# A change to a kernel

A Trainium2 kernel in raw Bass. Each change is traced through the code before it is run; then its result is given, and at the end why.

## The inputs

From the reference program:

~~~python
D_MODEL = 2048
BATCH = 1
SEQ = 128
DEPTH = 1
DEC_BATCH = 1
DEC_SEQ = 512
PAST_LEN = 256
GRID_W = 64
N_HEADS = 16
Q_LORA = 512
KV_LORA = 256
D_NOPE = 128
D_ROPE = 64
D_V = 128
ROPE_FREQS = D_ROPE // 4
ROPE_BASE = 10000.0
Q_BLOCK = 128
GM_WIDTH = 2048
GM_GROUPS = 8
GM_GC = GM_WIDTH // GM_GROUPS
CHUNK = 128
N_EXPERTS = 16
D_FF_EXPERT = D_MODEL // 2
EC_FACTOR = 2
IN_SPLITS = (Q_LORA, KV_LORA, D_ROPE, GM_WIDTH, GM_WIDTH, D_MODEL, D_MODEL)
IN_WIDTH = sum(IN_SPLITS)
EPS = 1e-6
kernel_name = "hybrid_mla_gmlp_ec_diffusion_step"
_drawn_inputs = setup_inputs
def setup_inputs(seed: int = 0) -> dict:
    key = jax.random.key(seed)
    ks = jax.random.split(key, 32)
    f = jnp.float32
    nrm = lambda k, shape, s: jax.random.normal(k, shape, f) * s
    L, D, H = DEPTH, D_MODEL, N_HEADS
    return {
        'x_prompt': nrm(ks[0], (BATCH, SEQ, D), 1.0),
        'x_sample': nrm(ks[1], (DEC_BATCH, DEC_SEQ, D), 1.0),
        'c': nrm(ks[2], (DEC_BATCH, D), 1.0),
        'cache_ckv': nrm(ks[3], (DEC_BATCH, L, PAST_LEN, KV_LORA), 1.0),
        'cache_krope': nrm(ks[4], (DEC_BATCH, L, PAST_LEN, D_ROPE), 1.0),
        'c_ctx': nrm(ks[5], (D,), 1.0),
        'g_attn': 1.0 + nrm(ks[6], (L, D), 0.02),
        'g_ffn': 1.0 + nrm(ks[7], (L, D), 0.02),
        'w_ada': nrm(ks[8], (L, D, 6 * D), 0.5 * D ** -0.5),
        'b_ada': nrm(ks[9], (L, 6 * D), 0.02),
        'w_in': nrm(ks[10], (L, D, IN_WIDTH), D ** -0.5),
        'g_qa': 1.0 + nrm(ks[11], (L, Q_LORA), 0.02),
        'w_qb': nrm(ks[12], (L, Q_LORA, H * (D_NOPE + D_ROPE)), Q_LORA ** -0.5),
        'g_kv': 1.0 + nrm(ks[13], (L, KV_LORA), 0.02),
        'w_uk': nrm(ks[14], (L, KV_LORA, H, D_NOPE), KV_LORA ** -0.5),
        'w_uv': nrm(ks[15], (L, KV_LORA, H, D_V), KV_LORA ** -0.5),
        'w_o_mla': nrm(ks[16], (L, H * D_V, D), (H * D_V) ** -0.5),
        'g_sgu': 1.0 + nrm(ks[17], (L, GM_WIDTH), 0.02),
        'w_s': nrm(ks[18], (L, GM_GROUPS, CHUNK, CHUNK), CHUNK ** -0.5),
        'b_s': 1.0 + nrm(ks[19], (L, GM_GROUPS, CHUNK), 0.02),
        'w_o_gm': nrm(ks[20], (L, GM_WIDTH, D), GM_WIDTH ** -0.5),
        'w_out': nrm(ks[21], (L, D, D), D ** -0.5),
        'w_router': nrm(ks[22], (L, D, N_EXPERTS), D ** -0.5),
        'w_e1': nrm(ks[23], (L, N_EXPERTS, D, D_FF_EXPERT), D ** -0.5),
        'w_e3': nrm(ks[24], (L, N_EXPERTS, D, D_FF_EXPERT), D ** -0.5),
        'w_e2': nrm(ks[25], (L, N_EXPERTS, D_FF_EXPERT, D), D_FF_EXPERT ** -0.5),
        'g_final': 1.0 + nrm(ks[26], (D,), 0.02),
    }
def setup_inputs(seed=0):
    import zlib
    import numpy as np
    out = dict(_drawn_inputs(seed))
    spreads = {}
    factors = {'cache_ckv': 8.0,
     'cache_krope': 8.0,
     'g_attn': 2.893,
     'g_ffn': 8.0,
     'g_qa': 8.0,
     'w_qb': 2.703,
     'g_kv': 2.708,
     'w_uk': 3.105,
     'g_sgu': 8.0,
     'b_s': 8.0,
     'g_final': 2.896}
    for name, (base, spread) in spreads.items():
        noise = np.random.default_rng([zlib.crc32(name.encode()), seed]).standard_normal(out[name].shape)
        drawn = base * np.exp(spread * noise) if base else spread * noise
        out[name] = __import__('jax').numpy.asarray(drawn.astype(out[name].dtype))
    for name, factor in factors.items():
        out[name] = (out[name] * factor).astype(out[name].dtype)
    return out
~~~

## The kernel

This version passes the check below. Parts that the changes do not touch are left out, as marked.

~~~python
from contextlib import ExitStack
import numpy as np
import concourse.bass as bass
from concourse import mybir
ALU = mybir.AluOpType
ACT = mybir.ActivationFunctionType
AX = mybir.AxisListType
F32 = mybir.dt.float32
F32R = mybir.dt.float32r
U32 = mybir.dt.uint32
P = 128
D = 2048
KT = D // P
N_CTX, N_LAT = 128, 512
N_TOK = N_CTX + N_LAT
TT = N_TOK // P
N_PAST = 256
Q_LORA, KV_LORA, D_ROPE = 512, 256, 64
HEADS, D_NOPE, D_V = 16, 128, 128
# ... lines 20 to 27 left out
NC = 512
KG = 4
# ... lines 30 to 41 left out
        self.hi, self.split, self.used = sem(f"{name}_hi"), sem(f"{name}_split"), sem(f"{name}_used")
# ... lines 43 to 46 left out
    def new(self, name, shape, dtype):
        size = 4 * int(np.prod(shape[1:]))
        t = self.nc.alloc_sbuf_tensor_at(name, list(shape), dtype, offset=self.at)
        self.at += (size + 31) // 32 * 32
        assert self.at <= SBUF_TO, (name, self.at)
        return t
# ... lines 53 to 62 left out
def load_piece(sp, st, n, slot, dst, src):
    sp.wait_ge(st.split, n + 1)
    sp.dma_start(dst, src).then_inc(st.landed[slot], 16)
def piece_hi(act, st, n, slot, uses, dst, src):
    act.wait_ge(st.landed[slot], 16 * uses)
    act.wait_ge(st.used, n + 1)
    act.activation(dst, src, ACT.Copy).then_inc(st.hi, 1)
def piece_lo(dve, st, n, dst, src, hi):
    dve.wait_ge(st.hi, n + 1)
    dve.tensor_tensor(dst, src, hi.bitcast(F32), ALU.subtract).then_inc(st.split, 1)
def product(pe, out, x_hi, x_lo, w_hi, w_lo, first, last):
    pe.matmul(out, x_hi, w_hi, start=first, stop=False)
    pe.matmul(out, x_hi, w_lo, start=False, stop=False)
    return pe.matmul(out, x_lo, w_hi, start=False, stop=last)
# ... lines 77 to 99 left out
def phase_front(nc, M, I, W, O):
    m = Map(nc, M.phase_at)
    hT_at = m.at
    M.hT_hi = m.new("hT_hi", [P, KT, N_TOK], F32R)
    M.hT_lo = m.new("hT_lo", [P, KT, N_TOK], F32R)
    M.hT_end = m.at
    half = 4 * (KT // 2) * N_TOK
# ... lines 107 to 115 left out
    M.qk_at = m.at
# ... lines 117 to 131 left out
    M.qaT_hi, M.qaT_lo = (m.new(f"qaT_{h}", [P, KG, N_TOK], F32R) for h in ("hi", "lo"))
    m.at = kr_at
    M.krT_hi, M.krT_lo = (m.new(f"krT_{h}", [P, N_KEY], F32R) for h in ("hi", "lo"))
# ... lines 135 to 137 left out
    table = m.new("rope_rows_sb", [P, TT, 2 * D_ROPE], F32)
# ... lines 139 to 162 left out
    with ExitStack() as ctx:
# ... lines 164 to 181 left out
        q_sq, q_var, q_std, q_inv, q_hat, q_tr, q_hi, q_lo = (sem(f"q_{n}") for n in ("sq", "var", "std", "inv", "hat", "tr", "hi", "lo"))
        k_sq, k_var, k_std, k_inv, k_hat, k_tr, k_hi, k_lo = (sem(f"k_{n}") for n in ("sq", "var", "std", "inv", "hat", "tr", "hi", "lo"))
        rot_part, rot = sem("k_rot_part"), sem("k_rot")
# ... lines 185 to 239 left out
        def _(pool):
# ... lines 241 to 276 left out
            for dst, src in ((g_q[:], I["g_qa"].to_broadcast((P, Q_LORA))), (g_kv[:], I["g_kv"].to_broadcast((P, KV_LORA))),
                             (table[:], I["rope_rows"].rearrange("(t p) n -> p t n", p=P))):
                pool.dma_start(dst, src).then_inc(consts, 16)
# ... lines 280 to 287 left out
            pool.wait_ge(rot, 2)
# ... lines 289 to 317 left out
            for dst, src in ((M.qaT_hi, M.qaT_hi_d), (M.qaT_lo, M.qaT_lo_d), (M.krT_hi, M.kvT_hi_d[:, 2, :]), (M.krT_lo, M.kvT_lo_d[:, 2, :])):
                pool.dma_start(dst[:], src).then_inc(back_in, 16)
# ... lines 320 to 329 left out
        def _(act):
# ... lines 331 to 337 left out
            def turned(t):
                for q in range(2):
                    act.wait_ge(x_tr, 4 * t + q + 1)
                    act.activation(xT[:, 4 * q:4 * q + 4, bass.ts(t, P)], ps[q][:].rearrange("p (j n) -> p j n", j=4),
                                   ACT.Copy).then_inc(ev_act, 1)
            def rows(g):
# ... lines 344 to 346 left out
                act.activation(mod_rows[:], ps[5 + g % 2][:, 0:2 * P], ACT.Copy).then_inc(a_rows, 1)
            def modulated(g):
                for k in range(KG * g, KG * g + KG):
                    act.wait_ge(x_mod, 2 * k + 2)
                    act.activation(M.hT_hi[:, k, :], xT[:, k, :], ACT.Copy).then_inc(h_hi, 1)
            def dense_hi(n):
# ... lines 353 to 355 left out
                act.activation(w_piece(W.hi, n), draw[n % 2][:, 0:KG * WIDTH[n // KG]], ACT.Copy).then_inc(d_hi, 1)
# ... lines 357 to 373 left out
            def q_turned():
                for t in range(TT):
# ... lines 376 to 378 left out
                    act.activation(stg[t % 2][0][:], ps[6 + t % 2][:], ACT.Copy).then_inc(q_hi, 1)
            def k_turned():
                for t in range(KEYT):
# ... lines 382 to 390 left out
                    act.activation(stg[b][0][:, 0:3 * P], ps[6 + b][:, 0:3 * P] if t < TT else past[:, t - TT, :], ACT.Copy).then_inc(k_hi, 1)
            def gm_turned(i):
                for t in range(TT):
# ... lines 394 to 397 left out
                    act.activation(gmT[:, n % 2], ps[7][:].rearrange("p (j n) -> p j n", j=KG), ACT.Copy).then_inc(g_ev, 1)
# ... lines 399 to 405 left out
            act.activation(c_st[:, :, 0:2], csil[:].rearrange("p s t -> p t s"), ACT.Copy).then_inc(c_ok, 1)
# ... lines 407 to 435 left out
        def _(dve):
            def scaled(t):
                dve.wait_ge(x_sq, t + 1)
                dve.tensor_scalar(st[:, 1, t:t + 1], st[:, 0, t:t + 1], 1.0 / D, EPS, ALU.mult, ALU.add).then_inc(x_var, 1)
# ... lines 440 to 442 left out
                dve.tensor_scalar(x_row[t % 3][:], x_row[t % 3][:], st[:, 3, t:t + 1], None, ALU.mult).then_inc(x_hat, 1)
# ... lines 444 to 448 left out
            def columns(g):
                dve.wait_ge(a_tr, g + 1)
                turn = ps[7][:, 0:2 * P].rearrange("p (h s j r) -> p h s j r", h=2, s=2, j=2)[:, :, :, :, 0:2]
                for h in range(2):
                    dve.tensor_tensor(shift[:, g, h], turn[:, h, 0], b_sh[:, g, h], ALU.add).then_inc(mod_sc, 1)
                    dve.tensor_tensor(gain[:, g, h], turn[:, h, 1], b_sc[:, g, h], ALU.add).then_inc(mod_sc, 1)
                dve.wait_ge(mod_sc, 4 * g + 4)
                for h in range(2):
                    dve.scalar_tensor_tensor(gain[:, g, h], gain[:, g, h], 1.0, g_col[:, g, h], ALU.add, ALU.mult).then_inc(mod_ok, 1)
            def modulate(g):
                dve.wait_ge(mod_ok, 2 * g + 2)
                for k in range(KG):
                    h, j = k % 2, k // 2
                    for r, (a, b) in enumerate(((0, N_CTX), (N_CTX, N_TOK))):
                        part = xT[:, KG * g + k, a:b]
                        dve.tensor_scalar(part, part, gain[:, g, h, j, r:r + 1], shift[:, g, h, j, r:r + 1],
                                          ALU.mult, ALU.add).then_inc(x_mod, 1)
# ... lines 466 to 469 left out
            def dense_lo(n):
                w = KG * WIDTH[n // KG]
                dve.wait_ge(d_hi, n + 1)
                dve.tensor_tensor(w_piece(W.lo, n), draw[n % 2][:, 0:w], w_piece(W.hi, n).bitcast(F32), ALU.subtract).then_inc(d_split, 1)
# ... lines 474 to 485 left out
            def mod_rows2(b):
# ... lines 487 to 490 left out
                dve.tensor_tensor(row2[:], ps[5][:], bias2[:], ALU.add).then_inc(b_row, 1)
            def squares(done, n, src, dst):
                if n:
                    dve.wait_ge(done, n)
                dve.scalar_tensor_tensor(junk[:, 0:src.shape[-1]], src, 1.0, src, ALU.mult, ALU.mult, accum_out=dst).then_inc(done, 1)
# ... lines 496 to 499 left out
            def q_norm():
# ... lines 501 to 504 left out
                dve.tensor_scalar(qst[:, 1, :], qst[:, 0, :], 1.0 / Q_LORA, EPS, ALU.mult, ALU.add).then_inc(q_var, 1)
                dve.wait_ge(consts, 48)
                inverse(q_std, q_inv, qst)
                for t in range(TT):
                    dve.scalar_tensor_tensor(ev[:, t, :], ev[:, t, :], qst[:, 3, t:t + 1], g_q[:], ALU.mult, ALU.mult).then_inc(q_hat, 1)
# ... lines 510 to 513 left out
            def k_norm():
# ... lines 515 to 519 left out
                dve.tensor_scalar(kst[:, 1, :], kst[:, 0, :], 1.0 / KV_LORA, EPS, ALU.mult, ALU.add).then_inc(k_var, 1)
                raw = ev[:, :, KV_LORA:KVR]
                dve.tensor_tensor(kr_cos[:], raw, table[:, :, 0:D_ROPE], ALU.mult).then_inc(rot_part, 1)
                H = D_ROPE // 2
                for h in range(2):
                    dve.tensor_tensor(kr_sin[:, :, bass.ts(h, H)], raw[:, :, bass.ts(1 - h, H)], table[:, :, bass.ts(2 + h, H)],
                                      ALU.mult).then_inc(rot_part, 1)
                dve.wait_ge(rot_part, 3)
                for h in range(2):
                    dve.tensor_tensor(kr[:, :, bass.ts(h, D_ROPE)], kr_cos[:], kr_sin[:], ALU.add).then_inc(rot, 1)
                inverse(k_std, k_inv, kst)
                for t in range(TT):
                    dve.scalar_tensor_tensor(ev[:, t, 0:KV_LORA], ev[:, t, 0:KV_LORA], kst[:, 3, t:t + 1], g_kv[:],
                                             ALU.mult, ALU.mult).then_inc(k_hat, 1)
# ... lines 534 to 545 left out
            def gm_variance():
                dve.wait_ge(g_sq, 4 * TT)
                dve.tensor_tensor(gsum[:, 0:2, :], gsum[:, 0:2, :], gsum[:, 2:4, :], ALU.add).then_inc(g_sum, 1)
                dve.wait_ge(g_sum, 1)
                dve.tensor_tensor(gst[:, 0, :], gsum[:, 0, :], gsum[:, 1, :], ALU.add).then_inc(g_sum, 1)
                dve.wait_ge(g_sum, 2)
                dve.tensor_scalar(gst[:, 1, :], gst[:, 0, :], 1.0 / D, EPS, ALU.mult, ALU.add).then_inc(g_var, 1)
            def gv_norm(i):
# ... lines 554 to 556 left out
                for t in range(TT):
                    dve.scalar_tensor_tensor(gvs[:, t, :], gvs[:, t, :], gst[:, 3, t:t + 1], gg[:], ALU.mult, ALU.mult).then_inc(g_hat, 1)
            def gm_mixed(i):
                for t in range(TT):
                    dve.wait_ge(g_mm, TT * i + t + 1)
                    dve.wait_ge(acc_free, TT * (GU + i) + t + 1)
                    for h in range(2):
                        c = slice(h * GC, (h + 1) * GC)
                        ins = dve.scalar_tensor_tensor(ev[:, t, c], ps[6][:, c], b_col[:, 2 * i + h:2 * i + h + 1], ev[:, t, c], ALU.add, ALU.mult)
# ... lines 566 to 604 left out
        def _(pe):
# ... lines 606 to 632 left out
            def dense(c, g, t):
# ... lines 634 to 640 left out
                for j in range(KG):
                    k = KG * g + j
                    ins = product(pe, ps[t][:, 0:w], M.hT_hi[:, k, bass.ts(t, P)], M.hT_lo[:, k, bass.ts(t, P)],
                                  W.hi[:, n % 2, bass.ts(j, w)], W.lo[:, n % 2, bass.ts(j, w)], k == 0, k == KT - 1)
                if t == TT - 1:
                    ins.then_inc(d_used, 1)
                elif g == KG - 1:
# ... lines 648 to 667 left out
            def k_turn(t):
                pe.wait_ge(k_hat, t + 1)
                pe.wait_ge(rot, 2)
# ... lines 671 to 737 left out
                    if i % KT == KT - 1 and i < BLOCKS * KT:
                        sum_rows(i // KT)
HW_K, HW_V = 2 * D_NOPE, 2 * D_V
HW_N, HW_R = KG * D_NOPE, KG * 2 * D_ROPE
HW_ALL = HW_K + HW_N + HW_R + HW_V
def phase_heads(nc, M, I, W):
    m = Map(nc, W.at)
    raw = m.new("hw_raw", [P, 2, HW_ALL], F32)
    part_hi, part_lo = (m.new(f"hw_{h}", [P, 2, HW_K + HW_N + HW_R], F32R) for h in ("hi", "lo"))
    table = m.new("rope_cols_sb", [P, 2, N_TOK], F32)
    prob = [m.new(f"prob{b}", [P, LAT_KEYS], F32) for b in range(2)]
# ... lines 749 to 754 stand in the diff
    ckvT_hi, ckvT_lo = (m.new(f"ckvT_{h}", [P, 2, N_KEY], F32R) for h in ("hi", "lo"))
    two = lambda name, shape: [[m.new(f"{name}_{h}{b}", shape, F32R) for h in ("hi", "lo")] for b in range(2)]
    qn, kn, v = two("qn", [P, N_TOK]), two("kn", [P, N_KEY]), two("v", [P, KEYT, D_V])
    qr = [m.new(f"qr{b}", [P, N_TOK], F32R) for b in range(2)]
    pT = [m.new(f"pT_{h}", [P, LAT_KEYS // P, N_LAT], F32R) for h in ("hi", "lo")]
    pTc = [m.new(f"pTc_{h}", [P, N_CTX], F32R) for h in ("hi", "lo")]
    red = m.new("softmax_cols", [P, 4, 3], F32)
    assert m.at <= M.qk_at
    LT = N_LAT // P
    HALF = LAT_KEYS // 2
    with ExitStack() as ctx:
        sem = phase_semaphores(ctx, nc)
        pair = [ctx.enter_context(nc.psum_tensor(f"h_ps{b}", [P, 2, NC], F32)) for b in range(4)]
        raw_in = [sem("hw_in0"), sem("hw_in1")]
        w_hi, w_lo = sem("hw_hi_done"), sem("hw_lo_done")
        pq, pr, pk, pv = (sem(f"proj_{n}") for n in ("q", "rope", "k", "v"))
        rot_part, rot_sum, e_hi, e_lo = sem("rot_part"), sem("rot_sum"), sem("part_hi"), sem("part_lo")
        s_done, mx_ok, neg_ok, exp_ok, inv_ok, p_ok, t_done, pt_hi, pt_lo, o_done, o_ev = (
            sem(n) for n in ("s_done", "mx_ok", "neg_ok", "exp_ok", "inv_ok", "p_ok", "t_done", "pt_hi", "pt_lo", "o_done", "o_ev"))
# ... lines 774 to 780 left out
        def q_part(t, b):
            return t[:, b, HW_K:HW_K + HW_N].rearrange("p (j n) -> p j n", j=KG)
        def rope_part(t):
            return t[:, 0, HW_K + HW_N:HW_K + HW_N + HW_R].rearrange("p (j n) -> p j n", j=KG)
        def split_width(n):
            return HW_K + HW_N + (0 if n % 2 else HW_R)
        def own(n):
            return slice(D_ROPE * (n % 2), D_ROPE * (n % 2) + D_ROPE)
        def lat_scores(u):
            return pair[2 + u % 2][:, :, 0:HALF]
        def ctx_scores():
            return pair[2][:, 0, HALF:HALF + P]
        def cols(u):
            return slice(2 * (u % 2), 2 * (u % 2) + 1)
        @block.sync
        def _(sp):
            def load_head(n):
                if n >= 2:
                    sp.wait_ge(w_lo, n - 1)
# ... lines 800 to 802 left out
            sp.dma_start(table[:].rearrange("p a n -> p (a n)"), I["rope_cols"]).then_inc(tab_in, 16)
            sp.dma_start(ckvT[:, :, 0:N_TOK], M.ckvT_d).then_inc(kv_full, 16)
# ... lines 805 to 809 left out
            for a in range(HEADS):
                if a + 3 < HEADS:
                    load_head(a + 3)
                sp.wait_ge(o_ev, a + 1)
                sp.dma_start(M.oaT[bass.ts(a, D_V), :], o_sb[a % 2][:]).then_inc(o_out[a % 2], 16)
            for b in range(2):
                sp.wait_ge(o_out[b], 16 * (HEADS // 2))
        @block.gpsimd
        def _(pool):
            pool.dma_start(ckvT_hi[:], M.kvT_hi_d[:, 0:2, :]).then_inc(kv_in, 16)
            pool.dma_start(ckvT_lo[:], M.kvT_lo_d[:, 0:2, :]).then_inc(kv_in, 16)
            pool.wait_ge(kv_in, 32)
        @block.scalar
        def _(act):
            def weights(n):
                b = n % 2
# ... lines 826 to 839 stand in the diff
            def evac_v(n):
                act.wait_ge(pv, n + 1)
                act.activation(v[n % 2][0][:, 0:4, :], pair[1][:, 0, :].rearrange("p (t d) -> p t d", t=4), ACT.Copy)
                act.activation(v[n % 2][0][:, 4:KEYT, :], pair[1][:, 1, 0:(KEYT - 4) * P].rearrange("p (t d) -> p t d", d=P), ACT.Copy).then_inc(e_hi, 1)
            def exp(a, u):
                act.wait_ge(neg_ok, tile(a, u))
                if u == 0:
                    act.activation(prob_c[:], ctx_scores(), ACT.Exp, bias=red[:, 1, 1:2], scale=SM_SCALE, accum_out=red[:, 2, 1:2])
                act.activation(prob[u % 2][:].rearrange("p (c n) -> p c n", c=2), lat_scores(u), ACT.Exp, bias=red[:, 1, cols(u)],
                               scale=SM_SCALE, accum_out=red[:, 2, cols(u)]).then_inc(exp_ok, 1)
            def turn_hi(a, u):
                act.wait_ge(t_done, tile(a, u))
                if u == 0:
                    if a:
                        act.wait_ge(o_done, a)
                    act.activation(pTc[0][:], ctx_scores(), ACT.Copy)
                act.activation(pT[0][:, :, bass.ts(u, P)].rearrange("p (c k) q -> p c k q", c=2),
                               lat_scores(u).rearrange("p c (k q) -> p c k q", q=P), ACT.Copy).then_inc(pt_hi, 1)
            def evac_o(a):
# ... lines 859 to 861 left out
                act.activation(o_sb[a % 2][:, 0:N_CTX], pair[1][:, 1, 0:N_CTX], ACT.Copy)
                act.activation(o_sb[a % 2][:, N_CTX:], pair[1][:, 0, :], ACT.Copy).then_inc(o_ev, 1)
# ... lines 864 to 868 left out
            evac_v(0)
            for a in range(HEADS):
                ahead = a + 1 < HEADS
                if a:
                    turn_hi(a - 1, 3)
                exp(a, 0)
                if a + 2 < HEADS:
                    weights(a + 2)
                if ahead:
                    evac_qn(a + 1)
                if a:
# ... lines 880 to 888 stand in the diff
                turn_hi(a, 2)
                exp(a, 3)
                if ahead:
                    evac_v(a + 1)
            turn_hi(HEADS - 1, 3)
            evac_o(HEADS - 1)
        @block.vector
        def _(dve):
            lo = lambda out, src, hi: dve.tensor_tensor(out, src, hi.bitcast(F32), ALU.subtract)
            def weights(n):
                b = n % 2
                dve.wait_ge(w_hi, n + 1)
                w = slice(0, split_width(n))
                lo(part_lo[:, b, w], raw[:, b, w], part_hi[:, b, w]).then_inc(w_lo, 1)
            def evac_qn(n):
# ... lines 904 to 924 stand in the diff
                   kn[n % 2][0][:].rearrange("p (c n) -> p c n", c=2)).then_inc(e_lo, 1)
            def evac_v(n):
                dve.wait_ge(e_hi, 4 * n + 4)
                lo(v[n % 2][1][:, 0:4, :], pair[1][:, 0, :].rearrange("p (t d) -> p t d", t=4), v[n % 2][0][:, 0:4, :])
                lo(v[n % 2][1][:, 4:KEYT, :], pair[1][:, 1, 0:(KEYT - 4) * P].rearrange("p (t d) -> p t d", d=P),
                   v[n % 2][0][:, 4:KEYT, :]).then_inc(e_lo, 1)
            def top(a, u):
                dve.wait_ge(s_done, tile(a, u))
                n_mx = (LT + 1) * a + u + 2
                if u == 0:
                    dve.tensor_reduce(red[:, 0, 1:2], ctx_scores(), AX.X, ALU.max).then_inc(mx_ok, 1)
                dve.tensor_reduce(red[:, 0, cols(u)], lat_scores(u), AX.XY, ALU.max).then_inc(mx_ok, 1)
                dve.wait_ge(mx_ok, n_mx)
                both = slice(0, 2) if u == 0 else cols(u)
                dve.tensor_scalar(red[:, 1, both], red[:, 0, both], -SM_SCALE, None, ALU.mult).then_inc(neg_ok, 1)
            def divide(a, u):
                dve.wait_ge(exp_ok, tile(a, u))
                both = slice(0, 2) if u == 0 else cols(u)
                dve.reciprocal(red[:, 3, both], red[:, 2, both]).then_inc(inv_ok, 1)
                dve.wait_ge(inv_ok, tile(a, u))
                if u == 0:
                    dve.tensor_scalar(prob_c[:], prob_c[:], red[:, 3, 1:2], None, ALU.mult)
                dve.tensor_scalar(prob[u % 2][:], prob[u % 2][:], red[:, 3, cols(u)], None, ALU.mult).then_inc(p_ok, 1)
            def turn_lo(a, u):
                dve.wait_ge(pt_hi, tile(a, u))
                if u == 0:
                    lo(pTc[1][:], ctx_scores(), pTc[0][:])
                part = lambda h: pT[h][:, :, bass.ts(u, P)].rearrange("p (c k) q -> p c k q", c=2)
                lo(part(1), lat_scores(u).rearrange("p c (k q) -> p c k q", q=P), part(0)).then_inc(pt_lo, 1)
            weights(0)
            weights(1)
# ... lines 956 to 961 stand in the diff
            for a in range(HEADS):
                ahead = a + 1 < HEADS
                top(a, 0)
                if a:
                    turn_lo(a - 1, 3)
                divide(a, 0)
                if a + 2 < HEADS:
                    weights(a + 2)
                if ahead:
                    evac_qn(a + 1)
# ... lines 972 to 983 stand in the diff
                top(a, 3)
                turn_lo(a, 2)
                divide(a, 3)
                if ahead:
                    evac_v(a + 1)
# ... lines 989 to 1012 stand in the diff
                if n == 0:
                    pe.wait_ge(kv_in, 32)
                for half in range(2):
                    for k in range(2):
                        c = slice(half * N_KEY // 2, (half + 1) * N_KEY // 2)
                        ins = product(pe, pair[0][:, half, 0:N_KEY // 2], k_part(part_hi, b)[:, bass.ts(k, P)],
                                      k_part(part_lo, b)[:, bass.ts(k, P)], ckvT_hi[:, k, c], ckvT_lo[:, k, c],
                                      k == 0, k == 1)
# ... lines 1021 to 1033 stand in the diff
                    for k in range(2):
                        ins = pe.matmul(pair[1][:, t // 4, bass.ts(t % 4, P)], ckvT[:, k, bass.ts(t, P)],
                                        raw[:, b, split_width(n) + k * P:split_width(n) + (k + 1) * P], start=(k == 0), stop=(k == 1))
                ins.then_inc(pv, 1)
            def scores(a, u):
                b = a % 2
                if u == 0:
                    pe.wait_ge(e_lo, 4 * a + 3)
                    if a:
                        pe.wait_ge(pt_lo, tile(a - 1, 2))
                elif u == 1:
# ... lines 1045 to 1048 left out
                def one(out, rows, k0, k1):
                    product(pe, out, qn[b][0][:, rows], qn[b][1][:, rows], kn[b][0][:, k0:k1], kn[b][1][:, k0:k1], True, False)
                    pe.matmul(out, qr[b][:, rows], M.krT_hi[:, k0:k1], start=False, stop=False)
                    return pe.matmul(out, qr[b][:, rows], M.krT_lo[:, k0:k1], start=False, stop=True)
# ... lines 1053 to 1056 left out
                if u == 0:
                    ins = one(ctx_scores(), slice(0, P), 0, N_CTX)
                ins.then_inc(s_done, 1)
            def turn(a, u):
                pe.wait_ge(p_ok, tile(a, u))
                if u == 0:
                    pe.transpose(ctx_scores(), prob_c[:], M.ident[:])
                for k in range(LAT_KEYS // P):
                    ins = pe.transpose(pair[2 + u % 2][:, k // 3, bass.ts(k % 3, P)], prob[u % 2][:, bass.ts(k, P)], M.ident[:])
                ins.then_inc(t_done, 1)
            def mix(a):
                b = a % 2
                pe.wait_ge(e_lo, 4 * a + 8 if a + 1 < HEADS else 4 * a + 4)
                pe.wait_ge(pt_lo, tile(a, 3))
                product(pe, pair[1][:, 1, 0:N_CTX], v[b][0][:, 0, :], v[b][1][:, 0, :], pTc[0][:], pTc[1][:], True, True)
                for k in range(LAT_KEYS // P):
# ... lines 1073 to 1080 stand in the diff
                ahead = a + 1 < HEADS
                scores(a, 0)
# ... lines 1083 to 1095 stand in the diff
                    proj_k(a + 1)
                scores(a, 3)
                turn(a, 2)
                if ahead:
                    proj_v(a + 1)
            turn(HEADS - 1, 3)
            mix(HEADS - 1)
def phase_projects(nc, M, I, W):
    m = Map(nc, M.phase_at)
    x_hi, x_lo = (m.new(f"xT_{h}", [P, KT, N_TOK], F32R) for h in ("hi", "lo"))
    x_raw = m.new("xT_raw", [P, 2, KG, N_TOK], F32)
# ... lines 1107 to 1111 left out
    GM, MLA, OUT = range(3)
# ... lines 1113 to 1116 left out
    with ExitStack() as ctx:
        new = phase_semaphores(ctx, nc)
# ... lines 1119 to 1171 left out
        def _(pool):
# ... lines 1173 to 1185 left out
            for c in range(3 * N_CH):
                s, i = c // N_CH, c % N_CH
                for t in range(TT):
# ... lines 1189 to 1194 left out
                    elif s != MLA:
                        dst = M.ma if s == GM else M.xn
                        pool.dma_start(tile(dst, t, i), side[:, t, :]).then_inc(stored[t], 16)
# ... lines 1198 to 1211 left out
        def _(act):
            def weights(n):
# ... lines 1214 to 1216 left out
                act.activation(W.hi[:, n % 2, :], stage(n), ACT.Copy).then_inc(w_h, 1)
            def x_part(s, g):
                act.wait_ge(x_in[g % 2], 16 * (x_at(s, g) // 2 + 1))
                wait_free_group(act, s, g)
                act.activation(x_hi[:, KG * g:KG * g + KG, :], x_raw[:, g % 2], ACT.Copy).then_inc(x_h, 1)
            def back(i):
                for t in range(TT):
# ... lines 1224 to 1227 left out
                    act.activation(turned[:, n % 2], ps[5 + n % 2][:].rearrange("p (j n) -> p j n", j=KG), ACT.Copy).then_inc(tr_ev, 1)
            def last_hi():
                wait_free_group(act, OUT, KG - 1)
                for t in range(TT):
                    n = TT * (N_CH - 1) + t
                    act.wait_ge(tr, n + 1)
                    act.activation(x_hi[:, KT - KG:KT, bass.ts(t, P)], ps[5 + n % 2][:].rearrange("p (j n) -> p j n", j=KG), ACT.Copy).then_inc(x_h, 1)
            weights(0)
            act.wait_ge(x_in[0], 16)
            for k in range(KG):
                act.activation(x_hi[:, k, :], x_raw[:, 0, k, :], ACT.Copy).then_inc(first_h, 1)
# ... lines 1239 to 1257 left out
        def _(dve):
            sub = lambda out, src, hi: dve.tensor_tensor(out, src, hi.bitcast(F32), ALU.subtract)
            def weights(n):
                dve.wait_ge(w_h, n + 1)
                sub(W.lo[:, n % 2, :], stage(n), W.hi[:, n % 2, :]).then_inc(w_split, 1)
# ... lines 1263 to 1270 left out
            def combine(s, i):
# ... lines 1272 to 1274 left out
                for t in range(TT):
                    wait_acc(dve, s, i, t)
                    dve.wait_ge(side_in[t], 16 * (c + 1 if s == GM else 2 * c + 2 - N_CH if s == MLA else c + 1 + N_CH))
                    if s == OUT:
                        dve.tensor_tensor(more[:, t, :], ps[t][:], gate[:, i % 2, min(t, 1), :], ALU.mult).then_inc(acc_free, 1)
                        dve.wait_ge(acc_free, TT * c + t + 1)
                        dve.tensor_tensor(side[:, t, :], side[:, t, :], more[:, t, :], ALU.add).then_inc(res, 1)
                    elif s == MLA:
                        dve.tensor_tensor(side[:, t, :], ps[t][:], side[:, t, :], ALU.mult).then_inc(acc_free, 1)
                        dve.wait_ge(acc_free, TT * c + t + 1)
                        dve.tensor_tensor(more[:, t, :], side[:, t, :], more[:, t, :], ALU.add).then_inc(res, 1)
                    else:
                        dve.tensor_tensor(side[:, t, :], ps[t][:], side[:, t, :], ALU.mult).then_inc(acc_free, 1)
# ... lines 1288 to 1355 left out
def phase_route(nc, M, I, W):
    m = Map(nc, M.phase_at)
    M.gates = m.new("gates", [SLOTS, EXPERTS], F32)
    M.rows = m.new("rows", [SLOTS, EXPERTS], U32)
    M.route_at = m.at
# ... lines 1361 to 1375 left out
    with ExitStack() as ctx:
# ... lines 1377 to 1405 left out
        def _(act):
# ... lines 1407 to 1414 left out
            for t in range(TT):
                if t + 1 < TT:
                    norm(t + 1)
                for q in range(4):
# ... lines 1419 to 1421 left out
                    act.activation(hT[t % 2][:, 4 * q:4 * q + 4, :], ps[q][:].rearrange("p (j n) -> p j n", j=4), ACT.Copy).then_inc(h_ev, 1)
# ... lines 1423 to 1428 left out
        def _(dve):
            def norm(t):
                dve.wait_ge(sq, t + 1)
                dve.tensor_scalar(st[:, 1, t:t + 1], st[:, 0, t:t + 1], 1.0 / D, EPS, ALU.mult, ALU.add).then_inc(var, 1)
# ... lines 1433 to 1435 left out
                if t == 0:
                    dve.wait_ge(rows_in, 80)
                    for r in range(2):
                        dve.scalar_tensor_tensor(gain[:, r, :], gain[:, r, :], 1.0, g_row[:], ALU.add, ALU.mult).then_inc(gain_ok, 1)
                dve.wait_ge(gain_ok, 2)
                dve.scalar_tensor_tensor(xr[t % 2][:], xr[t % 2][:], st[:, 3, t:t + 1], gain[:, min(t, 1), :], ALU.mult, ALU.mult).then_inc(scaled, 1)
                dve.wait_ge(scaled, t + 1)
                dve.tensor_tensor(xr[t % 2][:], xr[t % 2][:], shift[:, min(t, 1), :], ALU.add).then_inc(h_ok, 1)
# ... lines 1444 to 1450 left out
            dve.tensor_scalar(sm[:, 1, :], sm[:, 0, :], -1.0, None, ALU.mult).then_inc(neg, 1)
            for t in range(TT):
# ... lines 1453 to 1455 left out
                dve.tensor_scalar(aff[:, t, :], aff[:, t, :], sm[:, 3, t:t + 1], None, ALU.mult).then_inc(aff_ok, 1)
# ... lines 1457 to 1473 left out
            dve.tensor_scalar(idx_f[:, 0:CAP_LAT], idx_f[:, 0:CAP_LAT], float(N_CTX), None, ALU.add).then_inc(picks, 1)
# ... lines 1475 to 1504 left out
def phase_experts(nc, M, I, W):
# ... lines 1506 to 1523 left out
    with ExitStack() as ctx:
        sem = phase_semaphores(ctx, nc)
        pair = [ctx.enter_context(nc.psum_tensor(f"e_ps{b}", [P, 2, NC], F32)) for b in range(4)]
# ... lines 1527 to 1554 left out
        def _(pool):
# ... lines 1556 to 1563 left out
            def scatter(e):
# ... lines 1565 to 1568 left out
                pool.indirect_dma_start(out=M.xn, out_offset=bass.IndirectOffsetOnAxis(ap=cur_s[:, 0:1], axis=0),
                                        in_=y[:], in_offset=None, compute_op=ALU.add).then_inc(scattered, 16)
# ... lines 1571 to 1582 left out
        def _(act):
# ... lines 1584 to 1588 left out
            def rows_hi(e, g):
                act.wait_ge(x_tr, 3 * e + g + 4)
                dst, src = turned_rows(e, g, True)
                act.activation(dst, src, ACT.Copy).then_inc(x_hi, 1)
            def silu(e):
                act.wait_ge(s.used, NW + PB if isinstance(e, int) and e == 0 else NW + N0 + NP * (e - 1) + PB)
                act.activation(sil[:].rearrange("p (c n) -> p c n", c=2), pair[0][0:SLOTS, :, :], ACT.Silu).then_inc(sil_ok, 1)
            def hidden_hi(e):
                act.wait_ge(h_tr, e + 1)
                act.activation(hT_hi[:].rearrange("p (c k) n -> p c k n", c=2), pair[3][:, :, 0:HK // 2 * SLOTS].rearrange("p c (k n) -> p c k n", n=SLOTS),
                               ACT.Copy).then_inc(h_hi, 1)
# ... lines 1600 to 1631 left out
        def _(dve):
            dve.sem_inc(s.split, NS)
            sub = lambda out, src, part: dve.tensor_tensor(out, src, part.bitcast(F32), ALU.subtract)
            def lo(n, j, i):
                slot = j % NS
                w = j % NW if i is None else (N0 + j) % NW
                piece_lo(dve, s, n, W.lo[:, w, :], stage(slot), W.hi[:, w, :])
            def rows_lo(e, g):
                dve.wait_ge(x_hi, 3 * e + g + 1)
                dst, src = turned_rows(e, g, False)
                sub(dst, src, turned_rows(e, g, True)[0]).then_inc(x_lo, 1)
            def hidden(e):
                dve.wait_ge(s.used, NW + N0 if isinstance(e, int) and e == 0 else NW + N0 + NP * (e - 1) + 2 * PB)
                dve.wait_ge(sil_ok, e + 1)
                dve.tensor_tensor(hid[:].rearrange("p (c n) -> p c n", c=2), pair[1][0:SLOTS, :, :],
                                  sil[:].rearrange("p (c n) -> p c n", c=2), ALU.mult).then_inc(hid_ok, 1)
# ... lines 1648 to 1651 left out
            def out(e, c, n_end):
# ... lines 1653 to 1656 left out
                half = lambda t: t[:, bass.ts(c, D // 2)].rearrange("p (c n) -> p c n", c=2)
                dve.scalar_tensor_tensor(half(y), pair[2 + c][0:SLOTS, :, :], cur_gate[:], half(gate2), ALU.mult, ALU.mult).then_inc(y_ev, 1)
# ... lines 1659 to 1771 left out
def phase_final(nc, M, I, W, O):
# ... lines 1773 to 1777 left out
    with ExitStack() as ctx:
# ... lines 1779 to 1783 left out
        def _(sp):
# ... lines 1785 to 1788 left out
            for t in range(TT):
                sp.wait_ge(y_ok, t + 1)
                dst = O["y_prompt"][0] if t == 0 else O["y_sample"][0, bass.ts(t - 1, P), :]
                sp.dma_start(dst, xr[t][:]).then_inc(y_out, 16)
# ... lines 1793 to 1809 left out
        def _(dve):
            def variance(t):
                dve.wait_ge(sq, t + 1)
                dve.tensor_scalar(st[:, 1, t:t + 1], st[:, 0, t:t + 1], 1.0 / D, EPS, ALU.mult, ALU.add).then_inc(var, 1)
            variance(0)
            dve.wait_ge(g_in, 16)
            for t in range(TT):
# ... lines 1817 to 1819 left out
                dve.scalar_tensor_tensor(xr[t][:], xr[t][:], st[:, 3, t:t + 1], g_row[:], ALU.mult, ALU.mult).then_inc(y_ok, 1)
# ... lines 1821 to 1839 left out
def build(nc, I, O, phases=99):
    outer = ExitStack()
    M, W = Names(), Names()
    M.pool_sem = lambda name: outer.enter_context(nc.semaphore(name))
    keep = Map(nc, SBUF_FROM)
    M.ident = keep.new("ident", [P, P], F32)
    M.c_st = keep.new("c_st", [P, KT, 32], F32)
# ... lines 1847 to 1849 left out
    W.hi = keep.new("w_hi", [P, 3, PIECE], F32R)
    W.lo_at = keep.at
    W.lo = keep.new("w_lo", [P, 3, PIECE], F32R)
    M.phase_at = keep.at
    dram = lambda name, shape: nc.dram_tensor(name, shape, F32, kind="Internal").ap()
    M.mod = dram("mod", [2, 6 * D])
    M.acts = dram("acts", [N_TOK, 4 * D])
    M.oaT = dram("oaT", [D, N_TOK])
    M.ma = dram("ma", [N_TOK, D])
    M.mT = dram("mT", [D, N_TOK])
    M.xn = dram("xn", [N_TOK, D])
    M.h2 = dram("h2", [N_TOK, D])
    M.obT = dram("obT", [D, N_TOK])
    rounded = lambda name, shape: nc.dram_tensor(name, shape, F32R, kind="Internal").ap()
    M.qaT_hi_d, M.qaT_lo_d = (rounded(f"qaT_{h}_d", [P, KG, N_TOK]) for h in ("hi", "lo"))
    M.kvT_hi_d, M.kvT_lo_d = (rounded(f"kvT_{h}_d", [P, 3, N_KEY]) for h in ("hi", "lo"))
    M.ckvT_d = dram("ckvT_d", [P, 2, N_TOK])
# ... lines 1867 to 1908 left out
def kernel(**inputs):
# ... lines 1910 to 1912 left out
    arrays, I, O = {}, {}, {}
    front = {n: np.asarray(inputs[n]) for n in ("c", "c_ctx", "g_attn", "w_ada", "b_ada")}
    mix = {n: np.asarray(inputs[n]) for n in ("cache_ckv", "cache_krope", "w_s", "b_s")}
    own = {n: np.asarray(inputs[n]) for n in ("w_qb", "w_uk", "w_uv")}
# ... lines 1917 to 1925 left out
        I[name] = nc.dram_tensor(f"in_{name}", a.shape, mybir.dt.from_np(a.dtype), kind="ExternalInput").ap()
    for name, shape in _OUTS.items():
        O[name] = nc.dram_tensor(f"out_{name}", shape, F32, kind="ExternalOutput").ap()
# ... lines 1929 to 1931 left out
~~~

## The check

Each version is built for the chip and then run in the instruction-level simulator with its race detector on. The run must end, and the outputs must be finite and agree with the reference within bounds. A version can fail by a data race, a semaphore race, a deadlock, NaN or inf, wrong values, a read of memory that it has not written, or a refusal by the build. The simulator fills memory that was never written with NaN and refuses most reads of bytes that still belong to an earlier tile. The race detector takes semaphore waits and drains, with what follows from them, as order. Queue order serves between TensorE's matmuls and transposes, except in the row-tile case below; on another engine it does not order a compute instruction's write after an earlier compute instruction's read, whatever the distance. It also counts as data races, when nothing orders them, two engines on one PSUM bank and 32-partition quadrant, reads included; two matmuls from different row tiles of one tiling mode into one bank and quadrant; and two Pool instructions in which different Q7 cores both read or both write the same 16 partitions, the cores being counted from each operand's start partition. A wait on an engine's compute instruction covers its earlier compute instructions. Most reads of SBUF or PSUM bytes last written under another tensor's name are refused, padding included.

## Change 1, to the kernel above

~~~diff
--- before.py
+++ after.py
@@ -749,6 +749,7 @@
     prob_c = m.new("prob_ctx", [P, N_CTX], F32)
     o_sb = [m.new(f"oT{b}", [P, N_TOK], F32) for b in range(2)]
     rot = [m.new(f"rot{b}", [P, N_TOK], F32) for b in range(2)]
+    rot_sin = m.new("rot_sin", [P, N_TOK // 2], F32)
     assert m.at <= M.phase_at
     m = Map(nc, M.phase_at)
     ckvT = m.new("ckvT", [P, 2, N_KEY], F32)
@@ -826,14 +827,14 @@
                 act.wait_ge(raw_in[b], 16 * (n // 2 + 1))
                 if n >= 2:
                     act.wait_ge(pk, n - 1)
-                    act.wait_ge(pr, n // 2)
+                    act.wait_ge(pr, n)
                 act.activation(part_hi[:, b, 0:split_width(n)], raw[:, b, 0:split_width(n)], ACT.Copy).then_inc(w_hi, 1)
             def evac_qn(n):
                 act.wait_ge(pq, n + 1)
                 act.activation(qn[n % 2][0][:].rearrange("p (c n) -> p c n", c=2), pair[0][:, :, 0:N_TOK // 2], ACT.Copy).then_inc(e_hi, 1)
             def evac_qr(n):
-                act.wait_ge(rot_sum, n // 2 + 1)
-                act.activation(qr[n % 2][own(n), :], rot[0][own(n), :], ACT.Copy).then_inc(e_hi, 1)
+                act.wait_ge(rot_sum, 2 * (n // 2) + 2)
+                act.activation(qr[n % 2][own(n), :], rot[n // 2 % 2][own(n), :], ACT.Copy).then_inc(e_hi, 1)
             def evac_kn(n):
                 act.wait_ge(pk, n + 1)
                 act.activation(kn[n % 2][0][:].rearrange("p (c n) -> p c n", c=2), pair[0][:, :, 0:N_KEY // 2], ACT.Copy).then_inc(e_hi, 1)
@@ -880,9 +881,9 @@
                     evac_o(a - 1)
                 turn_hi(a, 0)
                 exp(a, 1)
+                turn_hi(a, 1)
                 if ahead:
                     evac_qr(a + 1)
-                turn_hi(a, 1)
                 exp(a, 2)
                 if ahead:
                     evac_kn(a + 1)
@@ -904,21 +905,20 @@
                 dve.wait_ge(e_hi, 4 * n + 1)
                 lo(qn[n % 2][1][:].rearrange("p (c n) -> p c n", c=2), pair[0][:, :, 0:N_TOK // 2],
                    qn[n % 2][0][:].rearrange("p (c n) -> p c n", c=2)).then_inc(e_lo, 1)
-            def rotate(n):
-                dve.wait_ge(pr, n // 2 + 1)
-                if n:
-                    dve.wait_ge(e_lo, 4 * n - 2)
-                halves = lambda ap: ap.rearrange("p (c n) -> p c n", c=2)
+            def rotate(j):
+                dve.wait_ge(pr, j + 1)
                 H = D_ROPE // 2
-                dve.tensor_tensor(halves(rot[0][:]), pair[1][:, :, 0:N_TOK // 2], halves(table[:, 0, :]), ALU.mult).then_inc(rot_part, 1)
+                toks = bass.ts(j % 2, N_TOK // 2)
+                dst = rot[j // 2 % 2]
+                dve.tensor_tensor(dst[:, toks], pair[1][:, j % 2, 0:N_TOK // 2], table[:, 0, toks], ALU.mult).then_inc(rot_part, 1)
                 for c in range(4):
-                    dve.tensor_tensor(halves(rot[1][bass.ts(c, H), :]), pair[1][bass.ts(c ^ 1, H), :, 0:N_TOK // 2],
-                                      halves(table[bass.ts(c ^ 1, H), 1, :]), ALU.mult).then_inc(rot_part, 1)
-                dve.wait_ge(rot_part, 5 * (n // 2) + 5)
-                dve.tensor_tensor(rot[0][:], rot[0][:], rot[1][:], ALU.add).then_inc(rot_sum, 1)
+                    dve.tensor_tensor(rot_sin[bass.ts(c, H), :], pair[1][bass.ts(c ^ 1, H), j % 2, 0:N_TOK // 2],
+                                      table[bass.ts(c ^ 1, H), 1, toks], ALU.mult).then_inc(rot_part, 1)
+                dve.wait_ge(rot_part, 5 * j + 5)
+                dve.tensor_tensor(dst[:, toks], dst[:, toks], rot_sin[:], ALU.add).then_inc(rot_sum, 1)
             def evac_qr(n):
                 dve.wait_ge(e_hi, 4 * n + 2)
-                lo(qr[n % 2][own(n + 1), :], rot[0][own(n), :], qr[n % 2][own(n), :]).then_inc(e_lo, 1)
+                lo(qr[n % 2][own(n + 1), :], rot[n // 2 % 2][own(n), :], qr[n % 2][own(n), :]).then_inc(e_lo, 1)
             def evac_kn(n):
                 dve.wait_ge(e_hi, 4 * n + 3)
                 lo(kn[n % 2][1][:].rearrange("p (c n) -> p c n", c=2), pair[0][:, :, 0:N_KEY // 2],
@@ -956,6 +956,7 @@
             dve.wait_ge(tab_in, 16)
             evac_qn(0)
             rotate(0)
+            rotate(1)
             evac_qr(0)
             evac_kn(0)
             evac_v(0)
@@ -972,12 +973,12 @@
                 top(a, 1)
                 turn_lo(a, 0)
                 divide(a, 1)
-                if ahead and a % 2:
-                    rotate(a + 1)
+                if a + 2 < HEADS:
+                    rotate(a + 2)
                 top(a, 2)
+                turn_lo(a, 1)
                 if ahead:
                     evac_qr(a + 1)
-                turn_lo(a, 1)
                 divide(a, 2)
                 if ahead:
                     evac_kn(a + 1)
@@ -989,24 +990,27 @@
             turn_lo(HEADS - 1, 3)
         @block.tensor
         def _(pe):
-            def proj_q(n, which):
+            def proj_q(n):
                 b = n % 2
-                if which == 0:
-                    pe.wait_ge(w_lo, n + 1)
-                    if n:
-                        pe.wait_ge(e_lo, 4 * n - 1)
-                elif n:
-                    pe.wait_ge(e_lo, 4 * n)
-                    if n >= 2:
-                        pe.wait_ge(o_ev, n - 1)
-                part = rope_part if which else lambda t: q_part(t, b)
+                pe.wait_ge(w_lo, n + 1)
+                if n:
+                    pe.wait_ge(e_lo, 4 * n - 1)
                 for half in range(2):
-                    for k in range(KG):
-                        c = slice(half * N_TOK // 2, (half + 1) * N_TOK // 2)
-                        ins = product(pe, pair[which][:, half, 0:N_TOK // 2], part(part_hi)[:, k, :],
-                                      part(part_lo)[:, k, :], M.qaT_hi[:, k, c], M.qaT_lo[:, k, c],
-                                      k == 0, k == KG - 1)
-                ins.then_inc(pr if which else pq, 1)
+                    ins = q_half(pair[0], half, q_part(part_hi, b), q_part(part_lo, b))
+                ins.then_inc(pq, 1)
+            def proj_rope(j):
+                if j >= 2:
+                    pe.wait_ge(w_lo, 2 * (j // 2) + 1)
+                    pe.wait_ge(e_lo, 4 * (j - 1))
+                    if j >= 3:
+                        pe.wait_ge(o_ev, j - 2)
+                q_half(pair[1], j % 2, rope_part(part_hi), rope_part(part_lo)).then_inc(pr, 1)
+            def q_half(out, half, hi, lo):
+                c = bass.ts(half, N_TOK // 2)
+                for k in range(KG):
+                    ins = product(pe, out[:, half, 0:N_TOK // 2], hi[:, k, :], lo[:, k, :], M.qaT_hi[:, k, c], M.qaT_lo[:, k, c],
+                                  k == 0, k == KG - 1)
+                return ins
             def proj_k(n):
                 b = n % 2
                 pe.wait_ge(e_lo, 4 * n + 1)
@@ -1021,13 +1025,9 @@
                 ins.then_inc(pk, 1)
             def proj_v(n):
                 b = n % 2
-                if n % 2:
-                    if n >= 2:
-                        pe.wait_ge(o_ev, n - 1)
-                    else:
-                        pe.wait_ge(e_lo, 4 * n)
-                else:
-                    pe.wait_ge(rot_sum, n // 2 + 1)
+                pe.wait_ge(rot_sum, min(n + 2, HEADS))
+                if n >= 2:
+                    pe.wait_ge(o_ev, n - 1)
                 if n == 0:
                     pe.wait_ge(kv_full, 48)
                 for t in range(KEYT):
@@ -1073,8 +1073,9 @@
                     ins = product(pe, pair[1][:, 0, :], v[b][0][:, k + 1, :], v[b][1][:, k + 1, :], pT[0][:, k, :], pT[1][:, k, :],
                                   k == 0, k == LAT_KEYS // P - 1)
                 ins.then_inc(o_done, 1)
-            proj_q(0, 0)
-            proj_q(0, 1)
+            proj_q(0)
+            proj_rope(0)
+            proj_rope(1)
             proj_k(0)
             proj_v(0)
             for a in range(HEADS):
@@ -1083,13 +1084,13 @@
                 if a:
                     turn(a - 1, 3)
                 if ahead:
-                    proj_q(a + 1, 0)
+                    proj_q(a + 1)
                 if a:
                     mix(a - 1)
                 scores(a, 1)
                 turn(a, 0)
-                if ahead and a % 2:
-                    proj_q(a + 1, 1)
+                if a + 2 < HEADS:
+                    proj_rope(a + 2)
                 scores(a, 2)
                 turn(a, 1)
                 if ahead:
~~~

### Trace

1. Hunks, in order.
- New SBUF tensor `rot_sin` [128, 320] F32, 1280 bytes per partition, in the `W.at` map.
- ACT `weights`: `pr` wait goes from n//2 to n. ACT `evac_qr`: waits `rot_sum` ≥ 2(n//2)+2, reads `rot[n//2%2]`.
- ACT loop: `turn_hi(a,1)` moves before `evac_qr(a+1)`.
- DVE `rotate(j)`: one token half per call, bank `pair[1][:, j%2]`, destination `rot[j//2%2]`, scratch `rot_sin`; the wait `e_lo ≥ 4n-2` is removed. DVE `evac_qr` reads `rot[n//2%2]`.
- DVE prologue gains `rotate(1)`; the loop calls `rotate(a+2)` for a ≤ 13; `turn_lo(a,1)` moves before `evac_qr`.
- PE: `proj_q` split into `proj_q`, `proj_rope(j)`, `q_half`; `proj_v` waits `rot_sum ≥ min(n+2,16)` and `o_ev ≥ n-1`; prologue and loop call `proj_rope`.

2. Counts. j runs 0..15, so `pr` and `rot_sum` reach 16 and `rot_part` reaches 80; `5*j+5` matches five increments per call. Pair p of heads (2p, 2p+1) uses j = 2p, 2p+1 and `rot[p%2]`. `evac_qr(n)` needs `rot_sum ≥ 2p+2`: n=0,1 need 2, n=2 needs 4, n=15 needs 16. All are reachable values. The order of `e_hi`/`e_lo` increments (qn, qr, kn, v) is unchanged: 4n+1..4n+4.

3. Deadlock? ACT `weights(a+2)` in trip a needs `pr ≥ a+2`, that is `proj_rope(a+1)`, issued in PE trip a-1 (prologue for a=0). ACT `evac_qr(2)` in trip 1 needs `rotate(3)`, in DVE trip 1 after `divide(1,1)`. `rotate(3)` needs `proj_rope(3)`, which needs `w_lo ≥ 3` (trip 0), `e_lo ≥ 8` (`evac_v(1)`, end of trip 0) and `o_ev ≥ 1` (`evac_o(0)`, earlier in ACT trip 1 than `exp(1,1)`). ACT `turn_hi(1,1)` needs PE `turn(1,1)`, needing `divide(1,1)` and `scores(1,2)`; DVE reaches `turn_lo(1,1)` after `top(1,2)`, before `evac_qr(2)`. `proj_v(a+1)` needs `rot_sum ≥ a+3`, `rotate(a+2)` of the same trip; for n=15 the min gives 16, met by `rotate(15)` in trip 13. The extra waits of `scores` for u ≥ 1 are left out. The printed waits form no cycle.

4. Rope weights. `rope_part` is slot 0, written by `weights(n)` for even n. `proj_rope(2)` (trip 0) and `proj_rope(3)` (trip 1) read head 2's rope columns, covered by `w_lo ≥ 3`. `weights(4)` in ACT trip 2 waits `pr ≥ 4`, which is `proj_rope(3)` done. DVE's `part_lo` write waits `w_hi`, following that. For j=0,1, `proj_q(0)` waited `w_lo ≥ 1`. Both directions are covered.

5. PSUM `pair[1]`. `proj_rope(a+2)` writes bank a%2. Earlier readers: `evac_v(a)` on ACT and DVE, covered by `e_lo ≥ 4(a+1)` (DVE waited `e_hi ≥ 4a+4`); `evac_o(a-1)`, covered by `o_ev ≥ a`; `rotate(a+1)` and before, on DVE ahead of `evac_v(a)`, covered because a wait covers earlier instructions of that engine. `rotate(a+2)` reads that bank after `pr`, so after both ACT readers. `proj_v(a+1)` writes both banks after `rot_sum ≥ a+3` and `o_ev ≥ a`. `mix(a)` waits `e_lo ≥ 4a+8`. In the prologue `rotate(0)` reads bank 0 while `proj_rope(1)` writes bank 1: separate banks. For `proj_v(15)` in trip 14, `evac_v(14)` is covered through `mix(13)`'s `e_lo ≥ 60`. No bank conflict appears.

6. `rot[p%2]` rewrite, with the removed `e_lo` wait. `rotate(4)` in trip 2 overwrites `rot[0]`, last read by `evac_qr(1)` (ACT, then DVE, `e_lo` = 6). `rotate(4)` waits `pr ≥ 5`; `proj_rope(4)` waited `e_lo ≥ 12`. In general 4(j-1) exceeds 4(j-3)+2. The chain through PE replaces the lost wait. `rotate(2)` writes `rot[1]` fresh; its two halves are written by j=2,3 before `evac_qr(2)` reads.

7. `rot_sin` in steady state. `rotate(j)` reads it in `dve.tensor_tensor(dst[:, toks], dst[:, toks], rot_sin[:], ALU.add).then_inc(rot_sum, 1)`; `rotate(j+1)` rewrites all 128 partitions in four instructions. Is that write ordered after the read? For j+1 = 2: `pr ≥ 3` follows `e_lo ≥ 4`, the DVE `evac_v(0)`, issued after `rotate(1)`, so the wait covers the add. For j+1 = a+2: `e_lo ≥ 4(a+1)` is `evac_v(a)` at the end of trip a-1, after `rotate(a+1)`. Trips 0..13 are ordered.

8. `rot_sin` in the prologue. DVE order: `evac_qn(0)`, `rotate(0)`, `rotate(1)`. Between the add of `rotate(0)` and the `rot_sin` writes of `rotate(1)` stand only `dve.wait_ge(pr, 2)` and the cos multiply into `rot[0][:, 320:640]`. `pr` reaches 2 on `proj_rope(1)`. With j=1 the `if j >= 2` block is skipped, so that call has no wait; PE before it has waited only on `w_lo ≥ 1` in `proj_q(0)`, from DVE `weights(0)`, long before `rotate(0)`. Nothing waits on `rot_sum ≥ 1` before the write; `dve.wait_ge(rot_part, 10)` comes after the four writes. The earlier `rot_part ≥ 5` wait precedes the add, so it does not cover it. What remains is DVE queue order, and the check states that on an engine other than TensorE queue order does not order a write after an earlier read, whatever the distance. The read of `rot_sin[:]` in `rotate(0)` and the write of `rot_sin[0:32, :]` in `rotate(1)` are unordered: a write-after-read race on SBUF, independent of schedule.

9. Operand legality. Each sin multiply has one PSUM input and one SBUF input starting at the same quadrant c^1, [32, 320], output at quadrant c. The add has two SBUF inputs, both starting at partition 0, [128, 320]. Matmul output is 320 fp32 columns, inside one 512-column bank, `start` set at k=0. All legal. `rot_sin` is fully written under its own name before the first read.

10. Space. The map from `W.at` must end below `M.phase_at`; `PIECE`, `LAT_KEYS` and `W.at` are left out, so the total cannot be formed, and growth is 1280 bytes.

11. Values. `toks` selects the same half in `dst`, `table` and `qaT` as the bank index j%2; `own(n)` rows of `rot[p%2]` serve heads 2p and 2p+1. Indexing agrees with the former computation.

12. Weighing. Counts, PSUM banks, weights and `rot` reuse close on printed waits. The one open fault is the `rot_sin` rewrite by `rotate(1)` against the add of `rotate(0)`, met in the prologue of the heads phase on every schedule. A space refusal would come earlier but cannot be shown. The forecast is a data race on `rot_sin`.

Verdict before the run: it fails with a data race (chance of passing: 6 in 100).

### Result

The version failed with a data race.

~~~text
RaceCondition: Single-core race (core 0)
WRITE(rot_sin_7538) without proper synchronization with prior op READ(rot_sin_7538) which is DVE instruction #436, but this WRITE is only synchronized with DVE instructions through #435.
Prior Instruction I-8238 : DVE TensorTensor wait:S[rot_part]>=5 out=[dt.float32@rot0_7536_set:[[640, 128], [1, 320]]] in=[dt.float32@rot0_7536_set:[[640, 128], [1, 320]], dt.float32@rot_sin_7538_set:[[320, 128], [1, 320]]] op=AluOpType.add  update:S[rot_sum]++1
Current Instruction I-8241 : DVE TensorTensor out=[dt.float32@rot_sin_7538_set:[[320, 32], [1, 320]]] in=[dt.float32@h_ps1_set+33280:[[1024, 32], [1, 320]], dt.float32@rope_cols_sb_7530_set+41920:[[1280, 32], [1, 320]]] op=AluOpType.mult  update:S[rot_part]++1
~~~

## Trying a fix

Step 8 found this fault: instruction #436 is the add of `rotate(0)`, waiting `rot_part` >= 5 and reading `rot_sin`; I-8241 is the first sin multiply of `rotate(1)`, synchronized only through #435. The repair must make `rotate(j)` wait for the preceding add, counted by `rot_sum`.

~~~diff
--- before.py
+++ after.py
@@ -908,4 +908,6 @@
             def rotate(j):
                 dve.wait_ge(pr, j + 1)
+                if j:
+                    dve.wait_ge(rot_sum, j)
                 H = D_ROPE // 2
                 toks = bass.ts(j % 2, N_TOK // 2)
~~~

Each call of `rotate` adds one to `rot_sum`, so at entry to `rotate(j)` exactly j increments have been issued, and the wait covers the last add before any write to `rot_sin`. The wait names only earlier work of the same engine and cannot deadlock. The failing version was built and ran, so space is no longer in doubt. The risk left is a later fault behind left-out waits in `scores`; the printed chains for banks, weights and `rot` close. Chance of passing: 90 in 100.

The patched version passed the check.

The run confirms the cure in the simulator; the patched version was not run on a chip. The add of `rotate(j-1)` now comes before the writes of `rot_sin`. Only `rotate(1)` needed the wait: for j of 2 and more, `e_lo` and `pr` already gave that order. Placed at the head, it also holds the cos multiply of `rotate(1)` behind that add, which this fault does not require. No part of the change is undone.

## Why change 1 failed

The rule that decides the case is the check's: on an engine other than TensorE, queue order does not order a write after an earlier read. In the old kernel each `rotate` after the first rewrote the scratch `rot[1]` only behind the wait `e_lo` >= 4n-2, and behind `pr`, whose projection had waited `e_lo` >= 4n. Removing the first wait is not what opened the race, since the chain through `pr` orders every later call; the change added the call `rotate(1)` directly after `rotate(0)`, and its projection has no wait on `e_lo`. The Trainium skill's "VectorE: DVE Perf Modes" reports stale same-engine reads after writes; this pair is a write after a read, so harm on a chip is not settled.

The trace in hindsight. Step 8 decided it and holds. Step 3 rested on left-out waits of `scores`, and step 10 on unprinted sizes. The failing run already settles step 10, since the build accepted the 1280 extra bytes. The patched version, which adds only the `rot_sum` wait, passed and so supports steps 3 to 5 and 9 for the simulator.

To carry over. When a scratch buffer is reused on one engine other than TensorE, for example by two calls of one function in a new prologue, check that each write over bytes read earlier is ordered after that read by a wait or a drain, directly or through a chain of them; waits guarded by `if j >= 2` do not cover the first trips.
